# Layer-norm tail of the last MLP block: more row tiles normalised wholly on the vector engine, and the vector step order rearranged

A Trainium2 kernel in raw Bass, reviewed for correctness before it was run.

## The reference

~~~python
import jax
import jax.numpy as jnp
from jax import lax
import numpy as np
D_MODEL = 1024
BATCH = 1
SEQ = 1024
DEPTH = 2
GRID_W = 64
CTX_LEN = 256
RET_HEADS = 8
RET_DK = 64
RET_DV = 64
QK_WIDTH = RET_HEADS * RET_DK
RET_WIDTH = RET_HEADS * RET_DV
CONV_CH = 512
CONV_WIDTH = 31
MIX_WIDTH = RET_WIDTH + CONV_CH
D_FF = 4 * D_MODEL
CHUNK = 128
ROPE_BASE = 10000.0
LN_EPS = 1e-5
DEEPNORM_ALPHA = (2 * DEPTH) ** 0.25
DEEPNORM_BETA = (8 * DEPTH) ** -0.25
Q_OFF = 0
K_OFF = Q_OFF + QK_WIDTH
V_OFF = K_OFF + QK_WIDTH
G_OFF = V_OFF + RET_WIDTH
A_OFF = G_OFF + RET_WIDTH
B_OFF = A_OFF + CONV_CH
IN_WIDTH = B_OFF + CONV_CH
kernel_name = 'hybrid_retention_conformer_dit'
def layer_norm(x, w, b):
    xf = x.astype(jnp.float32)
    mu = jnp.mean(xf, axis=-1, keepdims=True)
    var = jnp.mean(jnp.square(xf - mu), axis=-1, keepdims=True)
    y = (xf - mu) * lax.rsqrt(var + LN_EPS)
    return (y * w.astype(jnp.float32) + b.astype(jnp.float32)).astype(x.dtype)
def modulate(h, shift, scale):
    return h * (1.0 + scale) + shift
def adaln(cond, w_ada, b_ada):
    return jnp.split(jax.nn.silu(cond) @ w_ada + b_ada, 6, axis=-1)
def rope_tables(n):
    rows = n // GRID_W
    row = jnp.repeat(jnp.arange(rows, dtype=jnp.float32), GRID_W)
    col = jnp.tile(jnp.arange(GRID_W, dtype=jnp.float32), rows)
    n_freq = RET_DK // 4
    inv = ROPE_BASE ** (-jnp.arange(n_freq, dtype=jnp.float32) / n_freq)
    ang = jnp.concatenate([row[:, None] * inv, col[:, None] * inv], axis=-1)
    return jnp.cos(ang), jnp.sin(ang)
def apply_rope(t, cos, sin):
    c = cos.astype(t.dtype)
    s = sin.astype(t.dtype)
    t1 = t[..., 0::2]
    t2 = t[..., 1::2]
    return jnp.stack([t1 * c - t2 * s, t1 * s + t2 * c], axis=-1).reshape(t.shape)
def split_heads(t, d):
    b, n, _ = t.shape
    return t.reshape(b, n, RET_HEADS, d).transpose(0, 2, 1, 3)
def flip_seq(t):
    return t[:, :, ::-1]
def retention_scan(q, k, v, log_gamma, s0):
    b, h, n, _ = q.shape
    dv = v.shape[-1]
    nc = n // CHUNK
    lg = log_gamma.astype(jnp.float32)[:, None]
    idx = jnp.arange(CHUNK, dtype=jnp.float32)
    diff = idx[:, None] - idx[None, :]
    intra = jnp.where(diff >= 0, jnp.exp(lg[:, :, None] * jnp.maximum(diff, 0.0)), 0.0)
    q_dec = jnp.exp(lg * (idx + 1.0))
    k_dec = jnp.exp(lg * (CHUNK - 1.0 - idx))
    c_dec = jnp.exp(lg * CHUNK)
    def chunks(t):
        return t.astype(jnp.float32).reshape(b, h, nc, CHUNK, t.shape[-1]).transpose(2, 0, 1, 3, 4)
    def step(s, qkv):
        qc, kc, vc = qkv
        scores = jnp.einsum('bhid,bhjd->bhij', qc, kc) * intra
        o = (jnp.einsum('bhij,bhjv->bhiv', scores, vc)
             + jnp.einsum('bhid,bhdv->bhiv', qc * q_dec[..., None], s))
        s = s * c_dec[..., None] + jnp.einsum('bhjd,bhjv->bhdv', kc * k_dec[..., None], vc)
        return s, o
    s_fin, o = lax.scan(step, s0.astype(jnp.float32), (chunks(q), chunks(k), chunks(v)))
    return o.transpose(1, 2, 0, 3, 4).reshape(b, h, n, dv), s_fin
def final_state(k, v, log_gamma):
    length = k.shape[2]
    lg = log_gamma.astype(jnp.float32)[:, None]
    w = jnp.exp(lg * (length - 1.0 - jnp.arange(length, dtype=jnp.float32)))
    return jnp.einsum('bhjd,bhjv->bhdv', k.astype(jnp.float32) * w[..., None], v.astype(jnp.float32))
def retention_readout(o, g, gn_w, gn_b):
    mu = jnp.mean(o, axis=-1, keepdims=True)
    var = jnp.mean(jnp.square(o - mu), axis=-1, keepdims=True)
    on = (o - mu) * lax.rsqrt(var + LN_EPS)
    b, h, n, dv = on.shape
    on = on.transpose(0, 2, 1, 3).reshape(b, n, h * dv)
    on = (on * gn_w.astype(jnp.float32) + gn_b.astype(jnp.float32)).astype(g.dtype)
    return jax.nn.silu(g) * on
def conformer_conv(a, gate, conv_w, conv_b, ln_w, ln_b):
    u = a * jax.nn.sigmoid(gate)
    u = lax.conv_general_dilated(
        u, conv_w[:, None, :], window_strides=(1,),
        padding=[(CONV_WIDTH // 2, CONV_WIDTH // 2)],
        dimension_numbers=('NWC', 'WIO', 'NWC'),
        feature_group_count=CONV_CH) + conv_b
    return jax.nn.silu(layer_norm(u, ln_w, ln_b))
def mixer_output(o_ret, p, gn_w, gn_b, conv_w, conv_b, cln_w, cln_b, w_out):
    ret = retention_readout(o_ret, p[..., G_OFF:A_OFF], gn_w, gn_b)
    conv = conformer_conv(p[..., A_OFF:B_OFF], p[..., B_OFF:IN_WIDTH], conv_w, conv_b, cln_w, cln_b)
    return jnp.concatenate([ret, conv], axis=-1) @ w_out
def mlp_sublayer(h, shift, scale, gate, w1, w2, ln_w, ln_b):
    y = jnp.square(jax.nn.relu(modulate(h, shift, scale) @ w1)) @ w2
    return layer_norm(DEEPNORM_ALPHA * h + gate * y, ln_w, ln_b)
def setup_inputs(seed: int = 0) -> dict:
    key = jax.random.key(seed)
    ks = jax.random.split(key, 22)
    f32 = jnp.float32
    def nrm(k, shape, s):
        return jax.random.normal(k, shape, f32) * s
    base_rate = jnp.log(-jnp.log1p(-(2.0 ** (-5.0 - jnp.arange(RET_HEADS, dtype=f32)))))
    v_scale = jnp.ones((IN_WIDTH,), f32).at[V_OFF:G_OFF].set(DEEPNORM_BETA)
    return {
        'x': nrm(ks[0], (BATCH, SEQ, D_MODEL), 1.0),
        'c': nrm(ks[1], (BATCH, D_MODEL), 1.0),
        'ctx': nrm(ks[2], (BATCH, CTX_LEN, D_MODEL), 1.0),
        'c_ctx': nrm(ks[3], (D_MODEL,), 1.0),
        'w_ada': nrm(ks[4], (DEPTH, D_MODEL, 6 * D_MODEL), 0.5 * D_MODEL ** -0.5),
        'b_ada': nrm(ks[5], (DEPTH, 6 * D_MODEL), 0.01),
        'w_in': nrm(ks[6], (DEPTH, D_MODEL, IN_WIDTH), D_MODEL ** -0.5) * v_scale,
        'ret_log_rate_fwd': base_rate + nrm(ks[7], (DEPTH, RET_HEADS), 0.1),
        'ret_log_rate_bwd': base_rate + nrm(ks[8], (DEPTH, RET_HEADS), 0.1),
        'ret_gn_w': 1.0 + nrm(ks[9], (DEPTH, RET_WIDTH), 0.02),
        'ret_gn_b': nrm(ks[10], (DEPTH, RET_WIDTH), 0.02),
        'conv_w': nrm(ks[11], (DEPTH, CONV_WIDTH, CONV_CH), CONV_WIDTH ** -0.5),
        'conv_b': nrm(ks[12], (DEPTH, CONV_CH), 0.02),
        'conv_ln_w': 1.0 + nrm(ks[13], (DEPTH, CONV_CH), 0.02),
        'conv_ln_b': nrm(ks[14], (DEPTH, CONV_CH), 0.02),
        'w_out': nrm(ks[15], (DEPTH, MIX_WIDTH, D_MODEL), DEEPNORM_BETA * MIX_WIDTH ** -0.5),
        'ln1_w': 1.0 + nrm(ks[16], (DEPTH, D_MODEL), 0.02),
        'ln1_b': nrm(ks[17], (DEPTH, D_MODEL), 0.02),
        'w_ff1': nrm(ks[18], (DEPTH, D_MODEL, D_FF), D_MODEL ** -0.5),
        'w_ff2': nrm(ks[19], (DEPTH, D_FF, D_MODEL), DEEPNORM_BETA * D_FF ** -0.5),
        'ln2_w': 1.0 + nrm(ks[20], (DEPTH, D_MODEL), 0.02),
        'ln2_b': nrm(ks[21], (DEPTH, D_MODEL), 0.02),
    }
def reference(x, c, ctx, c_ctx, w_ada, b_ada, w_in, ret_log_rate_fwd, ret_log_rate_bwd,
              ret_gn_w, ret_gn_b, conv_w, conv_b, conv_ln_w, conv_ln_b, w_out,
              ln1_w, ln1_b, w_ff1, w_ff2, ln2_w, ln2_b):
    n = x.shape[1]
    cos, sin = rope_tables(n)
    zero_state = jnp.zeros((x.shape[0], RET_HEADS, RET_DK, RET_DV), jnp.float32)
    for l in range(DEPTH):
        last = l == DEPTH - 1
        sh1, sc1, g1, sh2, sc2, g2 = [t[:, None, :] for t in adaln(c, w_ada[l], b_ada[l])]
        csh1, csc1, cg1, csh2, csc2, cg2 = adaln(c_ctx, w_ada[l], b_ada[l])
        lg_f = -jnp.exp(ret_log_rate_fwd[l])
        lg_b = -jnp.exp(ret_log_rate_bwd[l])
        hc = modulate(ctx, csh1, csc1)
        if last:
            pkv = hc @ w_in[l][:, K_OFF:G_OFF]
            kc = split_heads(pkv[..., :QK_WIDTH], RET_DK)
            vc = split_heads(pkv[..., QK_WIDTH:], RET_DV)
            s_f = final_state(kc, vc, lg_f)
            s_b = final_state(flip_seq(kc), flip_seq(vc), lg_b)
        else:
            pc = hc @ w_in[l]
            qc = split_heads(pc[..., Q_OFF:K_OFF], RET_DK)
            kc = split_heads(pc[..., K_OFF:V_OFF], RET_DK) * (RET_DK ** -0.5)
            vc = split_heads(pc[..., V_OFF:G_OFF], RET_DV)
            oc_f, s_f = retention_scan(qc, kc, vc, lg_f, zero_state)
            oc_b, s_b = retention_scan(flip_seq(qc), flip_seq(kc), flip_seq(vc), lg_b, zero_state)
            mix_c = mixer_output(oc_f + flip_seq(oc_b), pc, ret_gn_w[l], ret_gn_b[l],
                                 conv_w[l], conv_b[l], conv_ln_w[l], conv_ln_b[l], w_out[l])
        p = modulate(x, sh1, sc1) @ w_in[l]
        q = apply_rope(split_heads(p[..., Q_OFF:K_OFF], RET_DK), cos, sin)
        k = apply_rope(split_heads(p[..., K_OFF:V_OFF], RET_DK), cos, sin) * (RET_DK ** -0.5)
        v = split_heads(p[..., V_OFF:G_OFF], RET_DV)
        o_f, _ = retention_scan(q, k, v, lg_f, s_f)
        o_b, _ = retention_scan(flip_seq(q), flip_seq(k), flip_seq(v), lg_b, s_b)
        mix_x = mixer_output(o_f + flip_seq(o_b), p, ret_gn_w[l], ret_gn_b[l],
                             conv_w[l], conv_b[l], conv_ln_w[l], conv_ln_b[l], w_out[l])
        x = layer_norm(DEEPNORM_ALPHA * x + g1 * mix_x, ln1_w[l], ln1_b[l])
        x = mlp_sublayer(x, sh2, sc2, g2, w_ff1[l], w_ff2[l], ln2_w[l], ln2_b[l])
        if not last:
            ctx = layer_norm(DEEPNORM_ALPHA * ctx + cg1 * mix_c, ln1_w[l], ln1_b[l])
            ctx = mlp_sublayer(ctx, csh2, csc2, cg2, w_ff1[l], w_ff2[l], ln2_w[l], ln2_b[l])
    return x
_drawn_inputs = setup_inputs
def setup_inputs(seed=0):
    import zlib
    import numpy as np
    out = dict(_drawn_inputs(seed))
    spreads = {}
    factors = {'b_ada': 6.312,
     'ret_log_rate_fwd': 22.648,
     'ret_log_rate_bwd': 22.712,
     'ret_gn_w': 41.925,
     'ret_gn_b': 41.938,
     'conv_b': 8.0,
     'conv_ln_w': 34.129,
     'conv_ln_b': 34.402}
    for name, (base, spread) in spreads.items():
        noise = np.random.default_rng([zlib.crc32(name.encode()), seed]).standard_normal(out[name].shape)
        drawn = base * np.exp(spread * noise) if base else spread * noise
        out[name] = jnp.asarray(drawn.astype(out[name].dtype))
    for name, factor in factors.items():
        out[name] = (out[name] * factor).astype(out[name].dtype)
    return out
~~~

## The kernel before

This version passed the check below.

Parts that the change does not touch are left out, as marked.

~~~python
from contextlib import ExitStack
import numpy as np
import concourse.bass as bass
from concourse import mybir
from concourse.alu_op_type import AluOpType as ALU
F32 = mybir.dt.float32
F32R = mybir.dt.float32r
ACT = mybir.ActivationFunctionType
AX = mybir.AxisListType
P = 128
D = 1024
KT = D // P
DEPTH = 2
CTX_TILES, LAT_TILES = 2, 8
NT = CTX_TILES + LAT_TILES
NTOK = NT * P
HEADS, DK = 8, 64
PAIRS = HEADS // 2
CONV = 512
TAPS = 31
REACH = TAPS // 2
FF = 4 * D
IN_WIDTH = 6 * 512
GRID_W = 64
EPS = 1e-5
ALPHA = float((2 * DEPTH) ** 0.25)
K_SCALE = DK ** -0.5
UNIT = 1024
BLK = 256
NBLK = FF // BLK
RING = 6
IN_UNITS, OUT_UNITS = 24, 8
LAYER_UNITS = IN_UNITS + OUT_UNITS + 4 * NBLK
UT = REACH + CTX_TILES * P + 2 * REACH + LAT_TILES * P + REACH
def tiles_of(layer):
    return list(range(0 if layer < DEPTH - 1 else CTX_TILES, NT))
def chunks_of(layer):
    lat = [(CTX_TILES, 4), (CTX_TILES + 4, 4)]
    return ([(0, CTX_TILES)] if layer < DEPTH - 1 else []) + lat
def run_order(layer, i):
    runs = list(range(len(chunks_of(layer))))
    return runs[1:] + runs[:1] if layer == 0 and i else runs
GROUPS = [("AB", 0), ("AB", 1), ("Q", 0), ("AB", 2), ("Q", 1), ("AB", 3), ("Q", 2), ("Q", 3)]
IN_HALVES = (3,)
UNIT_OF = {group: sum(2 if kind == "AB" else 4 for kind, _ in GROUPS[:i]) for i, group in enumerate(GROUPS)}
PROJ_BANKS = 3
DEEP = 4
ADA_FIRST = 2
ADA_OWN = list(range(ADA_FIRST, 6))
ADA_PIECES_FIRST = ADA_FIRST * KT
ADA_PIECES_OWN = len(ADA_OWN) * KT
def conv_chain(layer):
    lat = len(chunks_of(layer)) - 2
    return [(tap, r) for r in (*range(lat, lat + 2), *range(lat)) for tap in range(TAPS)]
def high_by_scalar(layer, which, j):
    if which == 0:
        return layer == 1 and (j < 4 or j % 2 == 1)
    return j % 2 == 1
def high_by_vector(layer, which, steps):
    return sum(not high_by_scalar(layer, which, j) for j in range(steps))
def whole_by_vector(layer, ln, j):
    return ln == "ln2" and j >= len(tiles_of(layer)) - (2 if layer == DEPTH - 1 else 1)
def last_kind(group):
    return "G" if group[1] in IN_HALVES else "Q"
F_ORDER = list(range(NT))
B_ORDER = [*range(CTX_TILES - 1, -1, -1), *range(NT - 1, CTX_TILES - 1, -1)]
def tile_order(p):
    return B_ORDER if p % 2 else F_ORDER
def item_order(layer, p):
    return [t for t in tile_order(p + 1) if t in tiles_of(layer)]
def mix_in_plan(layer):
    tiles = tiles_of(layer)
    runs = len(chunks_of(layer))
    steps = []
    for kind, i in GROUPS:
        if kind == "AB":
            steps += [(half, i, r) for r in run_order(layer, i) for half in "BA"]
        elif i in IN_HALVES:
            steps += [("K", i, t) for t in tile_order(i)] + [("G", i, t) for t in item_order(layer, i)]
        else:
            steps += [(kind, i, t) for t in tile_order(i)]
    def last_step(u):
        group = max((g for g in GROUPS if UNIT_OF[g] <= u), key=UNIT_OF.get)
        kind = last_kind(group) if group[0] == "Q" else "BA"[u - UNIT_OF[group]]
        return max(n for n, st in enumerate(steps) if st[:2] == (kind, group[1]))
    loads = [(u, 0 if u < RING else last_step(u - RING)) for u in range(4, IN_UNITS + 4)]
    chain = conv_chain(layer)
    group_end = {last_step(UNIT_OF[g] + (1 if g[0] == "AB" else 3)) for g in GROUPS}
    plan, evacs, posts, ready = [], list(range(len(steps))), [i for i, st in enumerate(steps) if st[0] in "QKG"], []
    scored, valued, evac_at, taps = set(), set(), {}, []
    keyed, asked, scans = set(), set(), [[(p, k) for p in range(PAIRS) for k in range(1, NT)] for _ in range(2)]
    items = [(p, t) for p in range(PAIRS) for t in item_order(layer, p)]
    n = 0
    pieces = [(s, k) for s in (() if layer else ADA_OWN) for k in range(KT)]
    finished, stored, pause, consumed, fetches = [], [], 3, False, [5]
    def load_units(count):
        for u, _ in loads[:count]:
            plan.append(("load", u))
            if u < IN_UNITS + 3:
                fetches.append(u + 2)
        del loads[:count]
    def freed_early(u, since, n):
        in_pair = u >= RING and any(g[0] == "Q" and 0 <= u - RING - UNIT_OF[g] < 3 for g in GROUPS)
        return since < n or (since == n and in_pair)
    while n < len(steps) or posts or len(valued) < PAIRS * len(tiles) or pieces or finished or stored:
# ... lines 106 to 128 left out
        else:
            late = n > len(steps) + 1
            following = [x for x in ready if x not in scored][:1]
            for x in following:
                plan.append(("scores", *x, late))
# ... lines 134 to 137 left out
        while evacs and evacs[0] <= n:
            kind, p, t = steps[evacs[0]]
            if kind in "QK" and p and t in tiles and (p - 1, t) not in valued:
                break
            if kind == "A":
# ... lines 143 to 159 left out
        for d, order in enumerate((F_ORDER, B_ORDER)):
            while scans[d]:
                p, j = scans[d][0]
                if (p, order[j - 1]) not in keyed or p and order[j] in tiles and (p - 1, order[j]) not in valued:
                    break
                plan.append(("scan", p, d, j))
# ... lines 166 to 200 left out
        n += 1
    assert not taps and not loads
    return steps, plan
def step_counts(layer, steps):
    tiles = tiles_of(layer)
    def before(counted):
        return [sum(counted(*st) for st in steps[:i]) for i in range(len(steps) + 1)]
    return {
        "B": before(lambda kind, i, t: kind == "B"),
# ... lines 210 to 230 left out
def layer_counts(l):
    n = len(tiles_of(l))
    runs = len(chunks_of(l))
    conv_steps, q_tiles, ret_steps = 4 * runs, PAIRS * NT, PAIRS * n
    roped, turned = q_tiles + len(IN_HALVES) * n, ret_steps + len(IN_HALVES) * n
    t_in, t_mlp = (1 + runs if l else runs) * KT, runs * KT
    hidden, shares = 2 * runs * NBLK, 2 * n * NBLK
    each = {
        1: "kdec_done mask_arg mask_exp zero_set",
        2: "dec_op one_added",
        n: "scaled cvt_done cnorm cn_var cn_pow conv_aff gn_cent gn_var gn_pow gn_norm mix_a mixtr_done "
           "cn_shift mix_hi mix_lo silu_g sq_done ln_var ln_pow ln_shift ln_act ln1_done ln2_var ln2_pow",
        n // 2: "ln_x ln_own",
    }
    counts = {name: k for k, names in each.items() for name in names.split()}
    counts.update(
# ... lines 247 to 251 left out
        z_done=2 * n, z_read=2 * n)
    whole = sum(whole_by_vector(l, "ln2", j) for j in range(n))
    for name in "ln2_shift ln2_act ln2_done".split():
        counts[name] = n - whole
    counts["ln2_whole"] = whole
    for name, odd in (("ln2_own", 0), ("ln2_x", 1)):
        counts[name] = sum(j % 2 == odd and not whole_by_vector(l, "ln2", j) for j in range(n))
    for name in "v_ready vdec_done u_evac".split():
        counts[name] = q_tiles
    for name in "evac_q qd_done sd_done score_done prob_done val_done comb_a comb_b comb_done".split():
        counts[name] = ret_steps
    for name in "h_done relu_done h_sq h_high h_split".split():
        counts[name] = hidden
    for name in "y_done y_gated y_read".split():
        counts[name] = shares
    pairs = {"g_st": 8 * ret_steps, "o_st": 8 * ret_steps}
    pairs["res_in"] = 8 * n
    return counts, pairs
def build(nc, x, c, ctx, c_ctx, w_ada, b_ada, w_in, rate_f, rate_b, gn_w, gn_b, conv_w, conv_b,
          cln_w, cln_b, w_out, ln1_w, ln1_b, w_ff1, w_ff2, ln2_w, ln2_b, const_cols, const_rope, out):
    es = ExitStack()
    with es:
        es.enter_context(nc.allow_non_contiguous_dma(reason="small per-channel columns"))
        def sb(name, shape, dt=F32):
            return es.enter_context(nc.sbuf_tensor(name, shape, dt))
        def sem(name):
            return es.enter_context(nc.semaphore(name))
        ada_d = nc.dram_tensor("ada_rows", (DEPTH, 2, 6 * D), F32, kind="Internal").ap()
        o_d = nc.dram_tensor("retention_rows", (DEPTH, NTOK, 512), F32, kind="Internal").ap()
        g_d = nc.dram_tensor("gate_rows", (DEPTH, NTOK, 512), F32, kind="Internal").ap()
        cv_d = nc.dram_tensor("conv_columns", (DEPTH, 4, P, NTOK), F32, kind="Internal").ap()
        x_d = nc.dram_tensor("residual_rows", (LAT_TILES * P, D), F32, kind="Internal").ap()
        X_WORDS, W_WORDS, H_WORDS, SLOTS = 2 * KT * NTOK, 4 * UNIT, 2 * NTOK, 2 * UNIT
        with nc.sbuf_tensor("plain_words", [P, X_WORDS + 2 * W_WORDS + 2 * H_WORDS], F32) as plain:
# ... lines 286 to 293 left out
        KEEP, Y_SIZE = 664, 6400
        WORK = KEEP + NT * D + Y_SIZE
# ... lines 296 to 329 left out
        XA = KEEP
        YA = XA + NT * D
        X = work[:, XA:YA].rearrange("p (t d) -> p t d", d=D)
# ... lines 333 to 367 left out
        H_AT = X_WORDS + 2 * W_WORDS
        ada_half = [plain[:, at + SLOTS:at + H_WORDS] for at in (H_AT, H_AT + H_WORDS)]
        ada_b = [work[:, WORK - 2 * P:WORK], plain[:, ADA_PIECES_FIRST * D:ADA_PIECES_FIRST * D + 2 * P]]
        banks = [es.enter_context(nc.psum_tensor(f"bank{i}", [P, 512], F32)) for i in range(8)]
# ... lines 372 to 389 left out
        S = {name: sem(name) for name in counts}
# ... lines 391 to 402 left out
        BEFORE = [counted_before(l) for l in range(DEPTH)]
        PLANS = [mix_in_plan(l) for l in range(DEPTH)]
        COUNTS = [step_counts(l, PLANS[l][0]) for l in range(DEPTH)]
# ... lines 406 to 449 left out
        def unit_released(eng, l, u):
# ... lines 451 to 459 left out
            else:
# ... lines 461 to 463 left out
                else:
                    eng.wait_ge(S["z_done"], s0["z_done"] + (g + 1) * len(tiles_of(l)))
        def slot_free(eng, l, u):
            n_in = IN_UNITS + OUT_UNITS
            if u < RING:
                if l and u < 2:
                    eng.wait_ge(S["h_done"], BEFORE[l]["h_done"])
                elif l:
                    eng.wait_ge(S["y_done"], BEFORE[l - 1]["y_done"] + 2 * len(tiles_of(l - 1)) * NBLK)
            elif u < n_in:
                unit_released(eng, l, u - RING)
# ... lines 475 to 539 left out
        def last_block(l):
# ... lines 541 to 546 left out
            return seq
        def by_vector(ln, j):
            return j % 2 == 1
        def beside_ln1(l):
# ... lines 551 to 583 left out
        def norm2_ready(eng, l, j):
# ... lines 585 to 587 left out
            if j + 1 > before:
                eng.wait_ge(S["ln2_whole"], s0["ln2_whole"] + j + 1 - before)
        def ln_source_ready(eng, l, which, t_last):
            if which:
                eng.wait_ge(S["ln1_done"], BEFORE[l]["ln1_done"] + tiles_of(l).index(t_last) + 1)
            elif l:
                norm2_ready(eng, l - 1, tiles_of(l - 1).index(t_last))
# ... lines 595 to 610 left out
        def _(sp):
# ... lines 612 to 650 left out
            for l in range(DEPTH):
# ... lines 652 to 683 left out
                R = len(conv_ranges(l))
# ... lines 685 to 802 left out
        def _(pe):
# ... lines 804 to 813 left out
            def transpose_step(l, which, j):
# ... lines 815 to 819 left out
                if l and which == 0 and 0 < j < nb:
                    pe.wait_ge(S["y_read"], s0["y_read"] - 2 * len(tiles_of(l - 1)) + shares_read(l - 1, tr_bank(0, j)))
                if j >= nb:
                    pe.wait_ge(S["split_in"], s0["split_in"] + base + j - nb + 1)
# ... lines 824 to 826 left out
            for l in range(DEPTH):
# ... lines 828 to 973 left out
                HB, YB = 2 * len(chunks), 2 * n
                u0 = l * LAYER_UNITS + IN_UNITS + OUT_UNITS
                def hidden(b, ci, first, halves=(0, 1), groups=range(KT)):
                    t0, nt = chunks[ci]
                    for f in halves:
# ... lines 979 to 992 left out
                        if groups[-1] == KT - 1:
                            mm.then_inc(S["h_done"], 1)
                def share(b, first, pieces=None, tiles=range(n)):
                    for ti in tiles:
                        t = T[ti]
                        if pieces and ti == n // 2:
                            ada_visit(*pieces)
                        for half in range(2):
# ... lines 1001 to 1006 left out
                            if yi >= share_reuse(l, yi) or not first:
                                pe.wait_ge(S["y_read"], s0["y_read"] + b * YB + (yi - share_reuse(l, yi) + 1))
                            for f in range(2):
                                wc = slice(half * 512, (half + 1) * 512)
# ... lines 1011 to 1040 left out
                for kind, i in last_block(l):
                    if kind == "hidden":
                        hidden(NBLK - 1, i // 2, False, [i % 2])
                    else:
                        share(NBLK - 1, False, None, [i])
        @block.scalar
        def _(act):
            fetch(act, 0, unit_parts(0, 0))
            act.wait_ge(cond_in, 32)
            nc.scalar.activation(cond_s, cond, ACT.Silu).then_inc(cond_ready, 1)
            def normalise(l, ln, j):
                t = tiles_of(l)[j]
                act.wait_ge(S[ln + "_shift"], BEFORE[l][ln + "_shift"] + j + 1)
                nc.scalar.activation(X[:, t, :], X[:, t, :], ACT.Identity, bias=shift[:, j % 2, :], scale=rs[:, j % 2, :]).then_inc(S[ln + "_act"], 1)
            def load(l, u):
                split_high(act, l, u, next_unit(l, u))
# ... lines 1057 to 1072 left out
            for l in range(DEPTH):
                s0, T = BEFORE[l], tiles_of(l)
                n = len(T)
                if l == 0:
# ... lines 1077 to 1090 left out
                R = len(conv_ranges(l))
                for a in plan:
# ... lines 1093 to 1117 left out
                    elif a[0] == "evac":
# ... lines 1119 to 1129 left out
                        else:
                            rope_at, kv_at, g = (counted[name][i] for name in ("rope", "kv", "gate"))
                            if rope_at >= 2:
                                act.wait_ge(S["rot_done"], s0["rot_done"] + 2 * (rope_at - 1))
                            own = slice(P if kind == "K" or not has_query(l, t) else 0, P if kind == "G" else 2 * P)
                            nc.scalar.activation(qk_raw[:, rope_at % 2, own], ps[:, own], ACT.Copy).then_inc(S["qk_ready"], 1)
                            if kind != "G":
# ... lines 1137 to 1222 left out
                for turn, steps_now in enumerate(beside_ln1(l)):
                    if 1 <= turn <= n:
                        normalise(l, "ln", turn - 1)
                    for i in steps_now:
                        modulate_step(l, 1, i)
                chunks = chunks_of(l)
                HB, YB = 2 * len(chunks), 2 * n
                u0 = l * LAYER_UNITS + IN_UNITS + OUT_UNITS
                def hidden(b, j, first=False):
                    nt = chunks[j // 2][1]
                    act.wait_ge(S["h_done"], s0["h_done"] + b * HB + (j + 1))
                    if j >= 2 or not first:
                        act.wait_ge(S["h_split"], s0["h_split"] + b * HB + (j - 1))
                    nc.scalar.activation(relu[:, j % 2, 0:nt * P], banks[j % 2][:, 0:nt * P], ACT.Relu).then_inc(S["relu_done"], 1)
                def next_weights(b, next_fetches):
                    for sl, following in enumerate(next_fetches):
                        if sl == 2:
                            act.wait_ge(S["y_done"], s0["y_done"] + b * YB + YB)
                        un = u0 + 4 + sl
                        if l and sl >= 2:
# ... lines 1243 to 1245 left out
                        nc.scalar.activation(slot(mlp_slot(l, sl), 0), raw[:, un % 2, :], ACT.Copy).then_inc(w_high, 1)
                        if following is not None:
                            act.wait_ge(w_ready, b * 4 + un)
                            fetch(act, (un + 1) % 2, following)
# ... lines 1250 to 1252 left out
                for kind, *at in first_block(l):
                    if kind == "turn":
                        modulate_step(l, 1, at[0])
                    elif at[2] == KT - 1:
                        ci, f = at[:2]
                        hidden(0, 2 * ci + f, True)
                        if ci == len(chunks) - 2 and f:
                            split_high(act, l, IN_UNITS + OUT_UNITS + 2, None)
                        if ci == len(chunks) - 1 and not f:
                            load(l, IN_UNITS + OUT_UNITS + 3)
                        if ci >= len(chunks) - 2 and f:
# ... lines 1264 to 1267 left out
                next_weights(0, [*rest_of(1), mlp_unit_parts(l, 2, 0)])
                with act.Fori(1, NBLK - 2) as b:
                    for j in range(HB):
                        hidden(b, j)
                    next_weights(b, [*rest_of(b + 1), mlp_unit_parts(l, b + 2, 0)])
                more = l + 1 < DEPTH
                for j in range(HB):
                    hidden(NBLK - 2, j)
                next_weights(NBLK - 2, [*rest_of(NBLK - 1), unit_parts(l + 1, 0) if more else None])
                seq = last_block(l)
                for p in range(len(seq) + 1):
                    if p < len(seq) and seq[p][0] == "hidden":
                        hidden(NBLK - 1, seq[p][1])
                    if p and seq[p - 1][0] == "share" and not whole_by_vector(l, "ln2", seq[p - 1][1]):
                        normalise(l, "ln2", seq[p - 1][1])
                    if more and len(seq) - p < 3:
                        if len(seq) - p == 2:
# ... lines 1285 to 1290 left out
        def _(pool):
# ... lines 1292 to 1295 left out
            for l in range(DEPTH):
                s0, T = BEFORE[l], tiles_of(l)
                n = len(T)
                for u in range(2 if l else 0, 4):
# ... lines 1300 to 1306 left out
                for a in plan:
                    if a[0] == "load":
                        split_low(pool, l, a[1])
                    elif a[0] == "evac" and steps[a[1]][0] in "QKG":
# ... lines 1311 to 1320 left out
                        tmp = rot_tmp.rearrange("p (h f e) -> p h f e", h=4, e=2)
                        heads = slice(2 if kind == "K" or not has_query(l, t) else 0, 2 if kind == "G" else 4)
                        src, dst, tmp = (piece[:, heads] for piece in (src, dst, tmp))
                        half = [P, heads.stop - heads.start, DK // 2]
# ... lines 1325 to 1331 left out
                        pool.wait_ge(S["rot_part"], s0["rot_part"] + 4 * (q + 1))
                        nc.gpsimd.tensor_tensor(dst[:, :, :, 0], dst[:, :, :, 0], tmp[:, :, :, 0], ALU.subtract).then_inc(S["rot_done"], 1)
                        nc.gpsimd.tensor_tensor(dst[:, :, :, 1], dst[:, :, :, 1], tmp[:, :, :, 1], ALU.add).then_inc(S["rot_done"], 1)
                        if kind == "G":
                            continue
                        pool.wait_ge(S["v_ready"], s0["v_ready"] + kv_at + 1)
                        if kv_at:
                            before = max(i for i in range(a[1]) if steps[i][0] in "QK")
                            pool.wait_ge(S["post_done"], s0["post_done"] + counted["rope"][before] + 1)
                        kd = k_dec_raw if (l == DEPTH - 1 and t < CTX_TILES) else k_dec
                        by_head = [P, 2, 2, DK]
                        nc.gpsimd.tensor_tensor(v_dec.rearrange("p (h d e) -> p h d e", h=2, d=2),
                                                v_sb[:, t, :].rearrange("p (h e) -> p h e", h=2).unsqueeze(2).to_broadcast(by_head),
                                                kd[:, 2 * p:2 * p + 2, :].unsqueeze(3).to_broadcast(by_head), ALU.mult).then_inc(S["vdec_done"], 1)
                for st in range(n + 1):
                    j = st - 1
                    if j >= 0:
                        o = X[:, T[j], 0:512]
                        if j == 0:
                            pool.wait_ge(S["rows_in"], s0["rows_in"] + 32)
                        pool.wait_ge(S["gn_norm"], s0["gn_norm"] + j + 1)
                        nc.gpsimd.tensor_tensor(o, o, rows[:, 0, :], ALU.mult).then_inc(S["gn_aff"], 1)
                        pool.wait_ge(S["gn_aff"], s0["gn_aff"] + 2 * j + 1)
                        nc.gpsimd.tensor_tensor(o, o, rows[:, 1, :], ALU.add).then_inc(S["gn_aff"], 1)
                        pool.wait_ge(S["gn_aff"], s0["gn_aff"] + 2 * j + 2)
                        pool.wait_ge(S["silu_g"], s0["silu_g"] + j + 1)
                        nc.gpsimd.tensor_tensor(o, o, g_in[:, j % DEEP, :], ALU.mult).then_inc(S["mix_a"], 1)
                    if st < n:
                        pool.wait_ge(S["cn_var"], s0["cn_var"] + st + 1)
                        if st >= 2:
                            pool.wait_ge(S["cnorm"], s0["cnorm"] + st - 1)
                        nc.gpsimd.tensor_tensor(rs[:, st % 2, :], mv[:, st % 2, 1:2], neg_half[:, 0:1], ALU.pow).then_inc(S["cn_pow"], 1)
                        pool.wait_ge(S["gn_var"], s0["gn_var"] + st + 1)
                        nc.gpsimd.tensor_tensor(gstat[:, st % 2, 2 * HEADS:], gstat[:, st % 2, HEADS:2 * HEADS], neg_half[:, 0:HEADS], ALU.pow).then_inc(S["gn_pow"], 1)
                    if st in (1, 2):
                        split_low(pool, l, IN_UNITS + 3 + st)
                for u in range(6, 10):
                    split_low(pool, l, IN_UNITS + u)
                def layer_norm_part(ln, done, ln_rows):
                    for st in range(n + 2):
                        if st < n:
                            pool.wait_ge(S[ln + "_var"], s0[ln + "_var"] + st + 1)
                            if st >= 2:
                                pool.wait_ge(S[ln + "_act"], s0[ln + "_act"] + st - 1)
                            nc.gpsimd.tensor_tensor(rs[:, st % 2, :], mv[:, st % 2, 1:2], neg_half[:, 0:1], ALU.pow).then_inc(S[ln + "_pow"], 1)
                        if st >= 2 and not whole_by_vector(l, ln, st - 2):
                            j = st - 2
                            xt = X[:, T[j], :]
                            if by_vector(ln, j):
                                pool.wait_ge(S[ln + "_x"], s0[ln + "_x"] + sum(by_vector(ln, i) for i in range(j + 1)))
                            else:
                                pool.wait_ge(S[ln + "_act"], s0[ln + "_act"] + j + 1)
                                nc.gpsimd.tensor_tensor(xt, xt, ln_rows[:, 0, :], ALU.mult).then_inc(S[ln + "_own"], 1)
                                pool.wait_ge(S[ln + "_own"], s0[ln + "_own"] + j // 2 + 1)
                            nc.gpsimd.tensor_tensor(xt, xt, ln_rows[:, 1, :], ALU.add).then_inc(done, 1)
                        if ln == "ln" and l and st in (1, 4):
                            gate_weights(0, u0 + 2 + (st > 1))
                        if ln == "ln2" and l + 1 < DEPTH and st in (5, 7):
                            split_low(pool, l + 1, (st - 5) // 2)
                u0 = l * LAYER_UNITS + IN_UNITS + OUT_UNITS
                def gate_weights(b, un):
                    pool.wait_ge(raw_in[un % 2], b * 64 + 32 * (un // 2 + 1))
                    nc.gpsimd.tensor_tensor(raw[:, un % 2, :], raw[:, un % 2, :], gate2[:, 0, :], ALU.mult).then_inc(w_gated, 1)
                pool.wait_ge(S["gate_in"], s0["gate_in"] + 32)
                if l:
                    pool.wait_ge(S["gate2_in"], s0["gate2_in"] + 32)
                layer_norm_part("ln", S["ln1_done"], ln1_rows)
                for u in (2, 3):
                    split_low(pool, l, IN_UNITS + OUT_UNITS + u)
                def mlp_block(b, units):
                    for sl in range(units):
                        un = u0 + 4 + sl
                        if l and sl >= 2:
                            gate_weights(b, un)
                        pool.wait_ge(w_high, b * 4 + (un + 1))
                        nc.gpsimd.tensor_tensor(slot(mlp_slot(l, sl), 1), raw[:, un % 2, :], slot(mlp_slot(l, sl), 0).bitcast(F32), ALU.subtract).then_inc(w_ready, 1)
                with pool.Fori(0, NBLK - 1) as b:
                    mlp_block(b, 4)
                pool.wait_ge(S["ln2_in"], s0["ln2_in"] + 32)
                layer_norm_part("ln2", S["ln2_done"], ln2_rows)
        @block.vector
        def _(dve):
            chained = [0]
            def link(ins):
                chained[0] += 1
                ins.then_inc(dve_chain, 1)
                dve.wait_ge(dve_chain, chained[0])
# ... lines 1419 to 1427 left out
            def split_step(l, which, j):
# ... lines 1429 to 1432 left out
                dve.wait_ge(S["mod_in"], s0["mod_in"] + base + j + 1)
                if not high_by_scalar(l, which, j):
                    nc.vector.tensor_copy(x_hi[:, k, cols], m32).then_inc(S["hi_in"], 1)
                    dve.wait_ge(S["hi_in"], s0["hi_in"] + (high_by_vector(l, 0, N_IN0) if which else 0) + high_by_vector(l, which, j + 1))
                nc.vector.tensor_tensor(x_lo[:, k, cols], m32, x_hi[:, k, cols].bitcast(F32), ALU.subtract).then_inc(S["split_in"], 1)
            def row_stats(par, t, done):
                for half in range(2):
                    nc.vector.bn_stats(bn[:, par, 6 * half:6 * half + 6], X[:, t, half * 512:(half + 1) * 512]).then_inc(dve_chain, 1)
# ... lines 1441 to 1443 left out
                nc.vector.tensor_scalar(mv[:, par, 1:2], mv[:, par, 1:2], EPS, None, ALU.add).then_inc(done, 1)
            def ln_shift(l, j, ln):
                dve.wait_ge(S[ln + "_pow"], BEFORE[l][ln + "_pow"] + j + 1)
                nc.vector.tensor_scalar(shift[:, j % 2, :], mv[:, j % 2, 0:1], rs[:, j % 2, :], -1.0, ALU.mult, ALU.mult).then_inc(S[ln + "_shift"], 1)
            def whole_centre(l, j):
                xt = X[:, tiles_of(l)[j], :]
                link(nc.vector.scalar_tensor_tensor(xt, xt, mv[:, j % 2, 0:1], ln2_rows[:, 0, :], ALU.subtract, ALU.mult))
            def whole_scale(l, j):
                xt = X[:, tiles_of(l)[j], :]
                dve.wait_ge(S["ln2_pow"], BEFORE[l]["ln2_pow"] + j + 1)
                nc.vector.scalar_tensor_tensor(xt, xt, rs[:, j % 2, :], ln2_rows[:, 1, :], ALU.mult, ALU.add).then_inc(S["ln2_whole"], 1)
            def ln_weight(l, j, ln, ln_rows):
                if by_vector(ln, j):
                    dve.wait_ge(S[ln + "_act"], BEFORE[l][ln + "_act"] + j + 1)
                    xt = X[:, tiles_of(l)[j], :]
                    nc.vector.tensor_tensor(xt, xt, ln_rows[:, 0, :], ALU.mult).then_inc(S[ln + "_x"], 1)
            for l in range(DEPTH):
                s0, T = BEFORE[l], tiles_of(l)
                n = len(T)
                for s in range(0 if l else ADA_FIRST):
# ... lines 1464 to 1482 left out
                R = len(runs)
# ... lines 1484 to 1625 left out
                for st, steps_now in enumerate(beside_ln1(l)):
# ... lines 1627 to 1631 left out
                    if 1 <= st <= n:
                        ln_shift(l, st - 1, "ln")
                    if st < n:
                        dve.wait_ge(S["z_read"], s0["z_read"] + n + st + 1)
                        row_stats(st % 2, T[st], S["ln_var"])
                    if st == 2:
                        dve.wait_ge(S["gate_in"], s0["gate_in"] + 32)
                    if st >= 2:
                        ln_weight(l, st - 2, "ln", ln1_rows)
                    for i in steps_now:
                        split_step(l, 1, i)
                chunks = chunks_of(l)
                HB, YB = 2 * len(chunks), 2 * n
                def hidden(b, j, first):
# ... lines 1646 to 1651 left out
                    dve.wait_ge(S["h_sq"], s0["h_sq"] + b * HB + (j + 1))
                    if j == 0 and not first:
                        dve.wait_ge(S["y_done"], s0["y_done"] + b * YB)
                    nc.vector.tensor_copy(h_hi[:, j % 2, cols], a32).then_inc(S["h_high"], 1)
                    dve.wait_ge(S["h_high"], s0["h_high"] + b * HB + (j + 1))
                    nc.vector.tensor_tensor(h_lo[:, j % 2, cols], a32, h_hi[:, j % 2, cols].bitcast(F32), ALU.subtract).then_inc(S["h_split"], 1)
                def share(b, first, tiles=range(n)):
                    for ti in tiles:
                        t = T[ti]
                        if first:
                            if ti == 0:
                                dve.wait_ge(S["gate2_in"], s0["gate2_in"] + 32)
                            dve.wait_ge(S["scaled"], s0["scaled"] + ti + 1)
                        for half in range(2):
                            yi = 2 * ti + half
                            hc = slice(half * 512, (half + 1) * 512)
                            dve.wait_ge(S["y_done"], s0["y_done"] + b * YB + (yi + 1))
                            gated = share_bank(l, yi)[:, :]
                            if not l:
                                nc.vector.tensor_tensor(gated, gated, gate2[:, cond_of(t), hc], ALU.mult).then_inc(S["y_gated"], 1)
                                dve.wait_ge(S["y_gated"], s0["y_gated"] + b * YB + (yi + 1))
                            nc.vector.tensor_tensor(X[:, t, hc], X[:, t, hc], gated, ALU.add).then_inc(S["y_read"], 1)
                for kind, *at in first_block(l):
                    if kind == "turn":
                        split_step(l, 1, at[0])
                    elif at[2] == KT - 1:
                        hidden(0, 2 * at[0] + at[1], True)
                share(0, True)
                if l == 0:
                    with dve.Fori(0, 6) as s:
                        for half in range(2):
                            b = s * 2 + (half + 1)
                            for j in range(HB):
                                hidden(b, j, False)
                            share(b, False)
                        dve.wait_ge(ada_used, s * KT + 7 * KT)
                        dve.wait_ge(bias_in, s * 64 + 64 * 7)
                        for q in range(4):
                            row = ada_bias_rows(ADA_FIRST, q)
                            last = nc.vector.tensor_tensor(row, ps_ada[32 * q:32 * q + 2, 0:2 * P], row, ALU.add)
                        last.then_inc(ada_row, 1)
                with dve.Fori(1 if l else 13, NBLK - 1) as b:
                    for j in range(HB):
                        hidden(b, j, False)
                    share(b, False)
                if l + 1 < DEPTH:
                    s1 = BEFORE[l + 1]
                    dve.wait_ge(S["small_in"], s1["small_in"] + 96)
                    nc.vector.tensor_scalar(modc[:, 1, :, :], modc[:, 1, :, :], 1.0, None, ALU.add).then_inc(S["one_added"], 1)
                dve.wait_ge(S["ln2_in"], s0["ln2_in"] + 32)
                seq = last_block(l)
                for p in range(len(seq) + 2):
                    if p < len(seq) and seq[p][0] == "hidden":
                        hidden(NBLK - 1, seq[p][1], False)
                    elif p < len(seq):
                        ti = seq[p][1]
                        share(NBLK - 1, False, [ti])
                    if 0 < p <= len(seq) and seq[p - 1][0] == "share":
                        if whole_by_vector(l, "ln2", seq[p - 1][1]):
                            dve.wait_ge(S["ln2_var"], s0["ln2_var"] + seq[p - 1][1] + 1)
                            whole_centre(l, seq[p - 1][1])
                        else:
                            ln_shift(l, seq[p - 1][1], "ln2")
                    if p < len(seq) and seq[p][0] == "share":
                        dve.wait_ge(S["y_read"], s0["y_read"] + (NBLK - 1) * YB + 2 * (ti + 1))
                        row_stats(ti % 2, T[ti], S["ln2_var"])
                    if p > 1 and seq[p - 2][0] == "share":
                        if whole_by_vector(l, "ln2", seq[p - 2][1]):
                            whole_scale(l, seq[p - 2][1])
                        else:
                            ln_weight(l, seq[p - 2][1], "ln2", ln2_rows)
                    if l + 1 < DEPTH and p >= len(seq) - 1:
                        for j in ((0, 1), (2, 3), (4, 5, 6, 7))[p - len(seq) + 1]:
                            split_step(l + 1, 0, j)
INPUTS = ["x", "c", "ctx", "c_ctx", "w_ada", "b_ada", "w_in", "ret_log_rate_fwd", "ret_log_rate_bwd",
          "ret_gn_w", "ret_gn_b", "conv_w", "conv_b", "conv_ln_w", "conv_ln_b", "w_out", "ln1_w", "ln1_b",
          "w_ff1", "w_ff2", "ln2_w", "ln2_b"]
def kernel(**inputs):
    import concourse.bacc as bacc
    from concourse.bass_utils import run_bass_kernel_spmd
    nc = bacc.Bacc("TRN2", target_bir_lowering=False, num_devices=1)
    arrays = {name: np.ascontiguousarray(inputs[name]) for name in INPUTS}
    arrays.update(shape_constants())
    args = [nc.dram_tensor(f"in_{name}", a.shape, mybir.dt.from_np(a.dtype), kind="ExternalInput").ap() for name, a in arrays.items()]
    out = nc.dram_tensor("out", (1, LAT_TILES * P, D), F32, kind="ExternalOutput").ap()
    build(nc, *args, out)
    result = run_bass_kernel_spmd(nc, [{f"in_{name}": a for name, a in arrays.items()}], core_ids=[0])
    return result.results[0]["out"]
~~~

## The change

In the last layer, the final four row tiles of the second layer norm, instead of two, are now finished on the vector engine by `whole_centre` and `whole_scale`, so the `X` rows of those tiles no longer pass through the scalar and gpsimd engines; the power stays on gpsimd. Since these tiles now come early enough for their `rs` column to be reused, gpsimd waits on `ln2_whole` where it used to wait on `ln2_act`. The vector loop also computes the statistics of the new tile before it finishes the previous one, so that gpsimd can start the next power sooner.

~~~diff
--- before.py
+++ after.py
@@ -58,9 +58,9 @@
     return j % 2 == 1
 def high_by_vector(layer, which, steps):
     return sum(not high_by_scalar(layer, which, j) for j in range(steps))
 def whole_by_vector(layer, ln, j):
-    return ln == "ln2" and j >= len(tiles_of(layer)) - (2 if layer == DEPTH - 1 else 1)
+    return ln == "ln2" and j >= len(tiles_of(layer)) - (4 if layer == DEPTH - 1 else 1)
 def last_kind(group):
     return "G" if group[1] in IN_HALVES else "Q"
 F_ORDER = list(range(NT))
 B_ORDER = [*range(CTX_TILES - 1, -1, -1), *range(NT - 1, CTX_TILES - 1, -1)]
@@ -1370,10 +1370,12 @@
                 def layer_norm_part(ln, done, ln_rows):
                     for st in range(n + 2):
                         if st < n:
                             pool.wait_ge(S[ln + "_var"], s0[ln + "_var"] + st + 1)
-                            if st >= 2:
+                            if st >= 2 and not whole_by_vector(l, ln, st - 2):
                                 pool.wait_ge(S[ln + "_act"], s0[ln + "_act"] + st - 1)
+                            elif st >= 2:
+                                pool.wait_ge(S["ln2_whole"], s0["ln2_whole"] + sum(whole_by_vector(l, ln, i) for i in range(st - 1)))
                             nc.gpsimd.tensor_tensor(rs[:, st % 2, :], mv[:, st % 2, 1:2], neg_half[:, 0:1], ALU.pow).then_inc(S[ln + "_pow"], 1)
                         if st >= 2 and not whole_by_vector(l, ln, st - 2):
                             j = st - 2
                             xt = X[:, T[j], :]
@@ -1705,17 +1707,17 @@
                         hidden(NBLK - 1, seq[p][1], False)
                     elif p < len(seq):
                         ti = seq[p][1]
                         share(NBLK - 1, False, [ti])
+                    if p < len(seq) and seq[p][0] == "share":
+                        dve.wait_ge(S["y_read"], s0["y_read"] + (NBLK - 1) * YB + 2 * (ti + 1))
+                        row_stats(ti % 2, T[ti], S["ln2_var"])
                     if 0 < p <= len(seq) and seq[p - 1][0] == "share":
                         if whole_by_vector(l, "ln2", seq[p - 1][1]):
                             dve.wait_ge(S["ln2_var"], s0["ln2_var"] + seq[p - 1][1] + 1)
                             whole_centre(l, seq[p - 1][1])
                         else:
                             ln_shift(l, seq[p - 1][1], "ln2")
-                    if p < len(seq) and seq[p][0] == "share":
-                        dve.wait_ge(S["y_read"], s0["y_read"] + (NBLK - 1) * YB + 2 * (ti + 1))
-                        row_stats(ti % 2, T[ti], S["ln2_var"])
                     if p > 1 and seq[p - 2][0] == "share":
                         if whole_by_vector(l, "ln2", seq[p - 2][1]):
                             whole_scale(l, seq[p - 2][1])
                         else:
~~~

## The check

The check is the build for the chip, then a run in the instruction-level simulator with its race detector on. The run must end, and the outputs must be finite and agree with the reference within bounds. The ways it can end:

A. it passes
B. a data race: two accesses to the same memory (SBUF, PSUM or DRAM) that nothing orders, a PSUM bank conflict among them
C. a semaphore race: a wait that different increments can meet, or an increment or clear that is not ordered with a wait and can change what the wait sees
D. deadlock or hang: instructions wait on each other for ever, whether the build finds the cycle, the simulator stops, or the run times out
E. NaN or inf turns up in an output or on the way
F. wrong values: finite, but they differ from the reference by more than the check allows
G. a read of memory that was never written or still holds another tile's data, or an access out of bounds
H. the build refuses the kernel: no space, an operand or instruction that the hardware rules do not allow, or a check of the builder such as low-precision accumulation
I. the chip stops the program with an error

## The review, before the run

In layer 1, n = 8, so the whole tiles are now j = 4..7; they were 6 and 7. In layer 0 only j = 9 of ten is whole, as before.

**Counts.** `layer_counts` derives everything from `whole_by_vector`. It gives `ln2_whole` = 4, `ln2_shift`/`ln2_act`/`ln2_done` = 4, `ln2_x` = 2 (tiles 1, 3) and `ln2_own` = 2 (tiles 0, 2). The scalar loop skips whole tiles by the same function, and so does the gpsimd affine part. These agree.

**`rs[:, st % 2, :]`, written by gpsimd.** At st = 4 and 5 it waits for `ln2_act` 3 and 4, after the scalar reads of tiles 2 and 3. At st = 6 and 7 the new branch waits for `ln2_whole` 1 and 2, after `whole_scale(4)` and `whole_scale(5)` have read the column. This is safe.

**Deadlock.** pow(6) needs `ln2_var` 7 and `ln2_whole` 1. `whole_scale(4)` needs `ln2_pow` 5, which needs only `ln2_var` 5 and `ln2_act` 3. pow(7) needs `whole_scale(5)`, which needs pow(5). There is no cycle.

**`X` rows.** `whole_centre` waits for its tile's `ln2_var`, and `link` completes it before `whole_scale`. No other engine normalises a whole tile. Safe.

**`shift` columns.** Only j = 0..3 use them. `ln_shift(j)` follows pow(j), which followed act(j-2). Safe.

**`mv[:, par, :]`, written by vector in `row_stats`, read by vector (mean) and by gpsimd (variance).** The gpsimd read is `mv[:, st % 2, 1:2]` in the pow. The column is written again two tiles later, so `row_stats(ti)` must come after pow(ti-2).

For an ordinary tile that order comes from `ln_shift`, which waits for `ln2_pow` one step after the tile's statistics. With the new order, step ti runs `row_stats(ti)` and then `ln_shift(ti-1)`. `ln_shift(ti-2)` ran one step before, so the reorder alone is safe for ordinary tiles.

A whole tile has no `ln_shift`. Its only vector wait on `ln2_pow` is in `whole_scale`, which runs two steps later, at `if p > 1 and seq[p - 2][0] == "share"`. That is after `row_stats` in the same pass. All hidden steps of the second chunk must precede share 4, so shares 4..7 should be adjacent:

- Share 5: `row_stats(5)`, `whole_centre(4)` (no pow wait), `ln_weight(3)`.
- Share 6: `row_stats(6)` rewrites `mv[:, 0, :]`, then `whole_centre(5)`, and only then `whole_scale(4)` waits for `ln2_pow` 5.

So nothing makes vector wait for pow(4) before it overwrites pow(4)'s input. The same holds for pow(5) and `row_stats(7)` on `mv[:, 1, :]`.

Indirect paths do not close it. `ln_weight(3)` needs `ln2_act` 4, which rests on `ln_shift(3)` and `ln2_pow` 4. That covers tile 3 but not tile 4. `y_done` comes from the tensor engine, which in this tail follows `y_read` and the hidden splits, not gpsimd. The new gpsimd wait protects `rs`, and it acts in the wrong direction to protect `mv`.

With two whole tiles the case could not arise, because tiles 8 and 9 do not exist in layer 1. The old vector order would not help either, since it also put `row_stats` before `whole_scale`.

In likely timing, gpsimd reads long before the overwrite, so values would probably be right. A detector that follows semaphore order should still report the pair. The lines of `row_stats` left out could hold a wait, but the function takes only the parity, the tile and the done semaphore, so a per-tile `ln2_pow` target there is improbable.

**Numerics and shapes.** The arithmetic is the same as for the existing whole tiles. There are no new operands or allocations.

Least trust: the reuse of `mv` by `row_stats(6)` and `row_stats(7)` against the gpsimd pow of tiles 4 and 5.

A 0.14, B 0.78, C 0.02, D 0.02, E 0.005, F 0.02, G 0.005, H 0.005, I 0.005

Forecast: B.

## The result

The version failed with a data race.

~~~text
RaceCondition: Single-core race (core 0)
WRITE(work) without proper synchronization with prior op READ(work) which is Pool instruction #1069, but this WRITE is only synchronized with Pool instructions through #1067.
Prior Instruction I-14867 :  PL TensorTensor wait:S[ln2_act]>=12 out=[dt.float32@work_set+448:[[17304, 128], [1, 1]]] in=[dt.float32@work_set+445:[[17304, 128], [1, 1]], dt.float32@work_set+132:[[17304, 128], [1, 1]]] op=AluOpType.pow  update:S[ln2_pow]++1
Current Instruction I-19903 : DVE BNStatsAggregate wait:S[dve_chain]>=234 out=[dt.float32@work_set+444:[[17304, 128], [1, 2]]] in=[dt.float32@work_set+420:[[17304, 128], [1, 12]]]  update:S[dve_chain]++1
~~~

## The repair

A later version passed the same check. Against the failing version:

~~~diff
--- before.py
+++ after.py
@@ -1704,18 +1704,20 @@
                 seq = last_block(l)
                 for p in range(len(seq) + 2):
                     if p < len(seq) and seq[p][0] == "hidden":
                         hidden(NBLK - 1, seq[p][1], False)
                     elif p < len(seq):
                         ti = seq[p][1]
                         share(NBLK - 1, False, [ti])
                     if p < len(seq) and seq[p][0] == "share":
                         dve.wait_ge(S["y_read"], s0["y_read"] + (NBLK - 1) * YB + 2 * (ti + 1))
+                        if ti >= 2 and whole_by_vector(l, "ln2", ti - 2):
+                            dve.wait_ge(S["ln2_pow"], s0["ln2_pow"] + ti - 1)
                         row_stats(ti % 2, T[ti], S["ln2_var"])
                     if 0 < p <= len(seq) and seq[p - 1][0] == "share":
                         if whole_by_vector(l, "ln2", seq[p - 1][1]):
                             dve.wait_ge(S["ln2_var"], s0["ln2_var"] + seq[p - 1][1] + 1)
                             whole_centre(l, seq[p - 1][1])
                         else:
                             ln_shift(l, seq[p - 1][1], "ln2")
                     if p > 1 and seq[p - 2][0] == "share":
                         if whole_by_vector(l, "ln2", seq[p - 2][1]):
~~~

## Why

The fault is the reuse of `mv[:, par, :]`. Vector writes it in `row_stats`, and gpsimd reads its variance in `nc.gpsimd.tensor_tensor(rs[:, st % 2, :], mv[:, st % 2, 1:2], neg_half[:, 0:1], ALU.pow)`. The same parity is written again two tiles later, so `row_stats(ti)` has to follow pow(ti-2).

For an ordinary tile that order comes from `ln_shift`. It opens with `dve.wait_ge(S[ln + "_pow"], BEFORE[l][ln + "_pow"] + j + 1)` and runs one step after the tile's statistics. A whole tile has no `ln_shift`. Its only vector wait on `ln2_pow` is in `whole_scale`, which runs two steps after the share and, within that pass, after `row_stats`.

The line that brings the fault out is the 4 in `len(tiles_of(layer)) - (4 if layer == DEPTH - 1 else 1)`. In layer 1, n = 8. With two whole tiles, 6 and 7, the next users of their columns would be tiles 8 and 9, which do not exist. With four, whole tiles 4 and 5 are followed by tiles 6 and 7 on the same columns.

The message fits by count. Layer 0 adds 10 - 1 = 9 to `ln2_act`. The wait `s0["ln2_act"] + st - 1` equals 12 at 9 + 4 - 1, so the gpsimd instruction is pow(4) of layer 1. It reads `work_set+445`. The vector aggregate writes two words from 444, so both touch `mv[:, 0, 1:2]`. The only later even tile of that layer is 6, so the writer belongs to `row_stats(6)`.

The sequence on vector is:

- Share 5: `row_stats(5)`, `whole_centre(4)`, and `ln_weight(3)` if share 3 stands directly before share 4, which the printed code does not show.
- Share 6: `row_stats(6)` overwrites the column, then `whole_centre(5)`, and only then `whole_scale(4)` waits for pow(4).

The latest pow that vector has waited for is pow(3), in `ln_shift(3)`. On gpsimd, pow(3) is followed by the bias add of tile 1 and then pow(4). If only such arithmetic instructions are numbered, these are #1067, #1068 and #1069, which matches "only synchronized with Pool instructions through #1067". How waits are numbered is not shown. The report also indicates that no hidden step stands between shares 4 and 6. A gap would have put `whole_scale(4)` before `row_stats(6)`.

The repair adds, before `row_stats`, `if ti >= 2 and whole_by_vector(l, "ln2", ti - 2)` and `dve.wait_ge(S["ln2_pow"], s0["ln2_pow"] + ti - 1)`. At ti = 6 the target is 5, reached when pow(4) completes. At ti = 7 it is 6, reached by pow(5). No other tile takes the branch, because layer 0's whole tile 9 has no tile 11.

This is a cure and not a silencing, since the overwrite now waits for the read itself. It closes no cycle: pow(4) needs `ln2_var` 5 and `ln2_act` 3, pow(5) needs 6 and 4, and all of these rest on earlier vector steps, `ln2_act` through the scalar engine.

The rest of the change stays in the passing version. The gpsimd wait on `ln2_whole` protects `rs` and cannot protect `mv`. Moving `row_stats` ahead of `ln_shift` is also not the cause by the code: `ln_shift(ti-2)` still runs a step earlier, and the old order put `row_stats` before `whole_scale` as well. Four whole tiles in the old order were not run.

The run stopped at the pair of pow(4) and `row_stats(6)`, so the matching pair of pow(5) and `row_stats(7)` follows from the code alone. The evidence does not settle whether any value would have been wrong.

## On a chip

The hazard is real on a chip. The Trainium skill's "Trainium Architecture — The Big Picture" says that engines run in parallel and synchronise only through semaphores, so a late gpsimd could take tile 6's variance for tile 4 and scale tile 4's rows wrongly. No run shows that gpsimd would be late enough, so a chip may often give correct numbers.

## The review in hindsight

The review named the cause and the letter. The step that decided it was to ask, for each reused buffer, which wait covers each kind of tile: "A whole tile has no `ln_shift`. Its only vector wait on `ln2_pow` is in `whole_scale`, which runs two steps later". It then wrote out shares 5 and 6 in order and found `row_stats(6)` ahead of the first wait for pow(4), which is the pair in the report.

It also kept the two directions apart. The new `ln2_whole` wait makes gpsimd wait for vector, which helps `rs` and leaves `mv` open. It cleared the reorder for ordinary tiles and explained why two whole tiles had been safe.

Two steps rested on inference: that shares 4 to 7 are adjacent, and that no wait hides in the unseen part of `row_stats`. Both were marked as likely and not certain. The report agrees with both as far as tile 6.

## What to carry to other kernels

When a change moves more items onto a shortcut path, list the waits the ordinary path performed and ask which of them also protected a buffer. Dropping `ln_shift` dropped the only timely wait for the gpsimd read of `mv`. A double-buffered column needs an order from each of its readers to its next writer, and a special case that was safe at the end of the loop can fail once an item two places later exists. Check each buffer shared by two engines in both directions, since a wait that guards one need not guard the other.
